# A change to a kernel

A Trainium2 kernel in raw Bass. Each change is traced through the code before it is run; then its result is given, and at the end why.

## The inputs

From the reference program:

~~~python
D_MODEL = 1024
BATCH = 1
SEQ = 256
DEPTH = 2
RET_HEADS = 4
RET_DK = 128
RET_DV = 256
RET_QK = RET_HEADS * RET_DK
RET_V = RET_HEADS * RET_DV
RET_CHUNK = 128
ROPE_BASE = 10000.0
SB_HEADS = 8
SB_DH = 64
SB_W = SB_HEADS * SB_DH
SB_BLOCK = 128
FF = ((8 * D_MODEL + 3 * 256 - 1) // (3 * 256)) * 256
NORM_EPS = 1e-6
IN_SPLITS = (RET_QK, RET_QK, RET_V, RET_V, SB_W, SB_W, SB_W, D_MODEL, D_MODEL)
IN_COLS = sum(IN_SPLITS)
HEAD_DIM = 64
MLA_HEADS = 8
MLA_Q_RANK = 256
MLA_KV_RANK = 128
MLA_NOPE = 64
MLA_ROPE = 32
MLA_V = 64
DSA_HEADS = 4
IDX_HEADS = 8
IDX_DIM = 32
DSA_TOPK_MAX = 256
DIL_CONFIGS = ((128, 1), (512, 4), (2048, 16))
DIL_HEADS = 4
MIX_WIDTH = (MLA_HEADS + DSA_HEADS + DIL_HEADS) * HEAD_DIM
ROPE_THETA = 500000.0
ROT_HEAD_DIMS = HEAD_DIM // 4
ROT_IDX_DIMS = IDX_DIM // 4
Q_BLOCK = 128
N_GROUPS = 4
EXPERTS_PER_GROUP = 8
TOP_K_IN_GROUP = 2
EXPERT_HIDDEN = 256
DEEPNORM_ALPHA = (2.0 * DEPTH) ** 0.25
DEEPNORM_BETA = (8.0 * DEPTH) ** -0.25
def setup_inputs(seed=0):
    out = dict(first_inputs(seed))
    for name, value in second_inputs(seed + 1).items():
        if name != "x":
            out[name + "_2"] = value
    return out
def setup_inputs(seed=0):
    import zlib
    import numpy as np
    out = dict(_drawn_inputs(seed))
    spreads = {}
    factors = {'mla_q_norm_2': 8.0,
     'mla_kv_norm_2': 7.293,
     'router_group_b_2': 7.055,
     'router_expert_b_2': 6.209}
    for name, (base, spread) in spreads.items():
        noise = np.random.default_rng([zlib.crc32(name.encode()), seed]).standard_normal(out[name].shape)
        drawn = base * np.exp(spread * noise) if base else spread * noise
        out[name] = __import__('jax').numpy.asarray(drawn.astype(out[name].dtype))
    for name, factor in factors.items():
        out[name] = (out[name] * factor).astype(out[name].dtype)
    return out
~~~

## The kernel

This version passes the check below. Parts that the changes do not touch are left out, as marked.

~~~python
from contextlib import ExitStack
import concourse.bass as bass
import numpy as np
from concourse import mybir
F32 = mybir.dt.float32
F32R = mybir.dt.float32r
I32 = mybir.dt.int32
U32 = mybir.dt.uint32
ALU = mybir.AluOpType
ACT = mybir.ActivationFunctionType
AX_X = mybir.AxisListType.X
P = 128
LAYERS = 2
SEQ = 256
TT = SEQ // P
D = 1024
# ... lines 17 to 42 left out
GROUPS, EXPERTS, EH = 4, 8, 256
# ... lines 44 to 53 left out
ROT_COLS = 56
MAGIC = 1.5 * 2.0 ** 23
class Turns:
    def __init__(self, seq, after=None):
# ... lines 58 to 66 left out
    def before(self, key, layer, more=0):
# ... lines 68 to 73 left out
    def __init__(self, sem, per, start=0):
        self.sem, self.per, self.start = sem, per, start
    def at(self, layer, k):
        return layer * self.per + (self.start + k)
# ... lines 78 to 143 left out
def constants():
# ... lines 145 to 154 left out
        for j0, i0, n, at in ((0, 0, SEQ, 0), (P, P, P, SEQ)):
# ... lines 156 to 158 left out
    freq, sign = [], []
# ... lines 160 to 166 left out
    return {
        "c_freq": np.tile(np.concatenate(freq).astype(np.float32), (P, 1)),
        "c_sign": f(np.tile(np.concatenate(sign), (P, 1))),
# ... lines 170 to 178 left out
def build(nc, src, out, debug=None):
# ... lines 180 to 184 left out
    with ctx:
        def sb(name, shape, dt=F32):
            return ctx.enter_context(nc.sbuf_tensor(name, shape, dt))
        def sem(name):
            return ctx.enter_context(nc.semaphore(name))
        def signal(name, per, start=0):
            return Signal(sem(name), per, start)
# ... lines 192 to 206 left out
        ring, at = sb_split("ring", [P, RING, UNIT])
        twin(ring, at, 0, RING * UNIT)
        ident = sb("ident", [P, P])
        suffix = sb("suffix", [P, P])
# ... lines 211 to 213 left out
        H = sb("H", [P, TT, D])
        xn, at = sb_split("xn", [P, TT, D])
        twin(xn, at, 0, TT * D)
        T8, at = sb_split("T8", [P, KT, SEQ])
# ... lines 218 to 222 left out
        freq = sb("freq", [P, 2, ROT_COLS])
        pos_i = sb("pos_i", [P, TT], I32)
# ... lines 225 to 228 left out
        arena, arena_base = sb_split("arena", [P, ARENA])
# ... lines 230 to 252 left out
        for buf in (rot_flat, qkT_flat, ST_flat, z_flat):
            twin_of(buf)
        gfinal = carve(D)
        rope1 = carve(TT, 256)
# ... lines 257 to 287 left out
        lng = carve(2, D)
# ... lines 289 to 293 left out
        before = carve(P)
        iota = carve(P)
        moments2_flat = carve(TT * 2 * 6)
        moments2 = moments2_flat.rearrange("p (t a n) -> p t a n", t=TT, a=2)
        mv2 = carve(TT, 2)
        rstd2 = carve(TT)
# ... lines 300 to 322 left out
        S = mqk[:, 0:6 * TRI].rearrange("p (a n) -> p a n", a=2)
# ... lines 324 to 334 left out
        hot = carve(TT, GROUPS)
# ... lines 336 to 344 left out
        ge = carve(TT, EXPERTS)
        ge2 = carve(TT, EXPERTS)
        gate_flat = carve(TT * GROUPS * EXPERTS)
        gate = gate_flat.rearrange("p (t g e) -> p t g e", t=TT, g=GROUPS)
        crank = carve(TT, GROUPS)
        rank = carve(TT)
# ... lines 351 to 353 left out
        pick = pick_flat.rearrange("p (g t n) -> p g t n", g=GROUPS, t=TT)
        pickT = carve(GROUPS, SEQ)
# ... lines 356 to 366 left out
        filled = [sem(f"filled{b}") for b in range(BANKS)]
        landed = [sem(f"landed{s}") for s in range(EXPERT_SLOTS)]
# ... lines 369 to 374 stand in the diff
        const_set = sem("const_set")
        dve_step = sem("dve_step")
        act_step = sem("act_step")
        pool_step = sem("pool_step")
        h_added = signal("h_added", 8, 1)
# ... lines 380 to 429 left out
        x_ready = signal("x_ready", 4, TT)
# ... lines 431 to 469 left out
        stat_done = signal("stat_done", 2)
        rstd_done = signal("rstd_done", 2)
        gained = signal("gained", 4)
# ... lines 473 to 475 left out
        shift_done = signal("shift_done", 1)
        gexp_done = signal("gexp_done", 1)
        diff_done = signal("diff_done", 1)
# ... lines 479 to 486 stand in the diff
        xg_low = signal("xg_low", 2 * GROUPS)
# ... lines 488 to 494 left out
        def wait_apart(eng, semaphore, count):
            eng.wait_ge(semaphore, count)
            eng.sem_inc(passed, 1)
# ... lines 498 to 569 left out
        def released(key, l, step=0):
# ... lines 571 to 598 left out
        def high_part(n, l, step=0):
# ... lines 600 to 605 left out
        def low_part(n, l, step=0):
# ... lines 607 to 617 left out
        def low_part2(n, l):
            nc.vector.wait_ge(high2_done.sem, high2_done.at(l, n + 1))
            slot = ring[:, units2[split2[n]], 0:used(split2[n])]
            nc.vector.tensor_tensor(split(slot), slot, split(high[:, n % HIGH, 0:used(split2[n])]),
                                    ALU.subtract).then_inc(low2_done.sem, 1)
# ... lines 623 to 642 left out
        def _(sp_):
# ... lines 644 to 659 left out
            def into(key):
                shape = {"gate": (8, 256), "up": (8, 256), "down": (2, 1024)}.get(
                    key[0], (4, 512) if key[0] in col else (2, 1024))
                return ring[:, units[key], :].rearrange("p (k n) -> p k n", k=shape[0])
            def wait_released(key, l):
# ... lines 665 to 675 stand in the diff
            for to, of in small:
                sp_.dma_start(to, of, allow_slow_non_contiguous=True).then_inc(const_in, 16)
            for l in range(LAYERS):
                if l > 0:
                    sp_.wait_ge(nT_act.sem, nT_act.at(l, 0))
                    sp_.wait_ge(nT_dve.sem, nT_dve.at(l, 0))
                for w, g in enumerate(("norm_mix", "norm_ffn")):
                    sp_.dma_start(gains[:, w, :], src[g][l].rearrange("(p k) -> p k", k=KT)).then_inc(gains_in.sem, 16)
                for n, key in enumerate(order):
# ... lines 685 to 692 left out
                    sp_.dma_start(into(key), source(key, l)).then_inc(landed[slot], 16)
# ... lines 694 to 797 left out
        def _(pe):
# ... lines 799 to 913 left out
            def down(p, l, step, begin=False, end=False):
                w = weights(("down", p), l, step)
                for j in range(2):
                    tile = 2 * p + j
                    pe.wait_ge(gu_done.sem, gu_done.at(l, tile + 1) + step * 4)
                    for i in range(4):
# ... lines 920 to 926 left out
                        if end and j == 1:
# ... lines 928 to 934 stand in the diff
                project("rq", l)
# ... lines 936 to 952 left out
                pe.wait_ge(rv_in.sem, rv_in.at(l, 4))
# ... lines 954 to 959 stand in the diff
                project("gr1", l)
# ... lines 961 to 1063 left out
                    fill(nc.tensor.matmul(acc[:, P:TRI], q[:, P:SEQ], k, start=True, stop=True), ("S", j, 0))
# ... lines 1065 to 1114 left out
            with pe.Fori(0, LAYERS) as l:
# ... lines 1116 to 1191 left out
                pe.wait_ge(x_ready.sem, x_ready.at(l, 2))
# ... lines 1193 to 1204 left out
                nc.tensor.matmul(acc[:, 8:12], ones[:], hot[:, 0, :], start=True, stop=False)
                fill(nc.tensor.matmul(acc[:, 8:12], ones[:], hot[:, 1, :], start=False, stop=True), ("ranks", 0))
                wait_apart(pe, npass_done.sem, npass_done.at(l, 1))
                passes = pe.value_load(npass[0:1, 0:1], min_val=1, max_val=2)
                with pe.Fori(0, 2) as ps_:
                    lp = l * 2 + ps_
# ... lines 1211 to 1217 stand in the diff
                                for t in range(TT):
                                    mm = nc.tensor.transpose(acc[:, (2 * i + t) * P:(2 * i + t + 1) * P],
                                                             pick[:, 2 * b + i, t, :], ident[:])
                            fill_p(mm, "pT", b)
                        acc = bank2(("slots", 0))
                        for g in range(GROUPS):
                            for t in range(TT):
                                mm = nc.tensor.matmul(acc[:, g * EXPERTS:(g + 1) * EXPERTS], pick[:, g, t, :],
                                                      gate[:, t, g, :], start=(t == 0), stop=(t == 1))
                        fill_p(mm, "slots")
                        pe.wait_ge(pickT_in.sem, pickT_in.at(lp, 2))
                        wait_apart(pe, gslot_in.sem, gslot_in.at(lp, 1))
                        def gate_up2(e, g):
                            pe.wait_ge(elow_done.sem, elow_done.at(lp, 2 * e + 2) + g * (2 * EXPERTS))
                            s_ = units2[("gate", 0, 0, e)]
                            w_ = [a.rearrange("p s (k n) -> p s k n", k=KT) for a in (ehigh[e % 2], slots_at(s_, 2))]
                            acc = bank2(("gu", 0, 0, e))
# ... lines 1235 to 1238 left out
                        def down2(e, g):
                            count = g * EXPERTS + e
                            pe.wait_ge(h2_done.sem, h2_done.at(lp, 1) + count)
# ... lines 1242 to 1245 left out
                            pe.wait_ge(*expert_landed("down", e, l, ps_, g))
                            w_ = slots_at(units2["down", 0, 0, e], 1)[:, 0, :]
                            pe.wait_ge(hT_in.sem, hT_in.at(lp, 1) + count)
# ... lines 1249 to 1258 left out
                        with pe.Fori(0, GROUPS) as g:
                            for b in range(2):
                                acc = bank2(("xg", 0, 0, b))
                                for k in range(4):
                                    for t in range(TT):
                                        mm = nc.tensor.matmul(acc[:, k * P:(k + 1) * P], H[:, t, 4 * b + k::8],
                                                              pick[:, bass.ds(g, 1), t, :].rearrange("p a n -> p (a n)"),
                                                              start=(t == 0), stop=(t == 1))
                                fill_p(mm, "xg", 0, b)
                            pe.wait_ge(xg_low.sem, xg_low.at(lp, 2) + g * 2)
                            gate_up2(0, g)
                            pe.wait_ge(yg_in.sem, yg_in.at(lp, 0) + g * 2)
                            for e in range(1, EXPERTS):
                                gate_up2(e, g)
                                down2(e - 1, g)
                            down2(EXPERTS - 1, g)
                        pe.wait_ge(yg_in.sem, yg_in.at(lp, 2 * GROUPS))
                        for i in range(4):
                            t, half = divmod(i, 2)
                            for g in range(GROUPS):
                                mm = nc.tensor.matmul(bank2(("sc", 0, i)), pickT[:, g, t * P:(t + 1) * P],
# ... lines 1280 to 1282 left out
                    with pe.Else():
                        pe.drain()
                        for b in range(BANKS):
                            n = sum(k[0] in PASS_KEYS and k[1] == 0 and r == b for k, (r, _) in banks2.place.items())
                            pe.sem_inc(filled[b], n)
                        pe.sem_inc(unit_read2.sem, GROUPS * (EXPERTS - 1))
        @block.scalar
        def _(act):
# ... lines 1291 to 1293 left out
            def square_sums(l, k0):
                act.wait_ge(h_added.sem, h_added.at(l, 2 * k0))
# ... lines 1296 to 1298 left out
            def norm_turned(name, l, w):
                for kp in range(4):
                    acc = content((name, kp), l)
                    for j in range(2):
                        nc.scalar.activation(split(T8[:, 2 * kp + j, :]), acc[:, j * SEQ:(j + 1) * SEQ], ACT.Copy,
                                             scale=gains[:, w, 2 * kp + j:2 * kp + j + 1]).then_inc(nT_act.sem, 1)
            def leave(key, l, to, signal_, scale=1.0):
                nc.scalar.activation(to, content(key, l), ACT.Copy, scale=scale).then_inc(signal_.sem, 1)
# ... lines 1307 to 1309 left out
            def flat(a):
                return a.rearrange("p a n -> p (a n)")
# ... lines 1312 to 1314 left out
            with act.Fori(0, LAYERS) as l:
# ... lines 1316 to 1391 left out
                def gate(p, step):
# ... lines 1393 to 1424 left out
            with act.Fori(0, LAYERS) as l:
# ... lines 1426 to 1483 left out
                for t in range(TT):
                    nc.scalar.activation(xn[:, t, :], H[:, t, :], ACT.Copy, scale=ALPHA).then_inc(resid_in.sem, 1)
# ... lines 1486 to 1491 left out
                wait_apart(act, npass_done.sem, npass_done.at(l, 1))
                passes = act.value_load(npass[0:1, 0:1], min_val=1, max_val=2)
                with act.Fori(0, 2) as ps_:
                    lp = l * 2 + ps_
                    def content_p(g, name, *key):
                        act.wait_ge(filled[banks2[(name, 0) + key]],
                                    pass_turn(name, key, l, ps_, g) + 1)
                        return bank2((name, 0) + key)
                    def expert_high(e, g):
                        for n, name in enumerate(("gate", "up")):
                            act.wait_ge(*expert_landed(name, e, l, ps_, g))
                            nc.scalar.activation(split(ehigh[e % 2][:, n, :]),
                                                 slots_at(units2[name, 0, 0, e], 1)[:, 0, :],
                                                 ACT.Copy).then_inc(ehigh_done.sem, 1)
                    def group(g, last):
                        for b in range(2):
                            nc.scalar.activation(split(flat(XG[:, 4 * b:4 * b + 4, :])),
                                                 content_p(g, "xg", 0, b), ACT.Copy).then_inc(xg_high.sem, 1)
                        for e in range(EXPERTS + 1):
# ... lines 1511 to 1514 left out
                            if e < EXPERTS:
                                acc = content_p(g, "gu", 0, e)
                                if e >= 2:
                                    act.wait_ge(h2_done.sem, h2_done.at(lp, e - 1) + g * EXPERTS)
                                nc.scalar.activation(sg[:, e % 2, :], acc[:, 0:EH],
                                                     ACT.Silu).then_inc(g2_silu.sem, 1)
                            if e >= 1:
                                acc = content_p(g, "hT", 0, e - 1)
                                nc.scalar.activation(hT[:, (e - 1) % 2, :], acc[:, 0:2 * P],
                                                     ACT.Copy).then_inc(hT_in.sem, 1)
                        for half in range(2):
                            nc.scalar.activation(
                                YG[:, bass.ds(g, 1), half * 512:(half + 1) * 512].rearrange("p a n -> p (a n)"),
                                content_p(g, "yg", 0, half), ACT.Copy).then_inc(yg_in.sem, 1)
                    with act.If(passes > ps_):
                        expert_high(0, 0)
                        nc.scalar.activation(flat(pickT[:, 0:2, :]), content_p(0, "pT", 0),
                                             ACT.Copy).then_inc(pickT_in.sem, 1)
                        with act.Fori(0, GROUPS - 1) as g:
                            group(g, False)
                        group(GROUPS - 1, True)
                    with act.Else():
                        act.drain()
                        for signal_, n in ((pickT_in, 1), (xg_high, 2 * GROUPS),
                                           (ehigh_done, 2 * GROUPS * EXPERTS), (g2_silu, GROUPS * EXPERTS),
                                           (hT_in, GROUPS * EXPERTS), (yg_in, 2 * GROUPS)):
                            act.sem_inc(signal_.sem, n)
        @block.vector
        def _(dve):
# ... lines 1544 to 1546 left out
            def normalise(l, k0):
                dve.wait_ge(sumsq.sem, sumsq.at(l, k0 + 2))
                nc.vector.tensor_scalar(stat[:, 2:4], stat[:, 0:2], 1.0 / D, EPS, ALU.mult,
                                        ALU.add).then_inc(meansq.sem, 1)
# ... lines 1551 to 1554 left out
            def norm_turned(name, l, w):
                content((name, 3), l)
                for kp in range(4):
                    acc = content((name, kp), l)
                    for j in range(2):
                        k = 2 * kp + j
                        if j == 0:
                            dve.wait_ge(nT_act.sem, nT_act.at(l, 8 * w + k + 2))
                        nc.vector.scalar_tensor_tensor(out=split(T8low[:, k, :]),
                                                       in0=acc[:, j * SEQ:(j + 1) * SEQ],
                                                       scalar=gains[:, w, k:k + 1], in1=split(T8[:, k, :]), op0=ALU.mult,
                                                       op1=ALU.subtract).then_inc(nT_dve.sem, 1)
            def leave_low(key, l, to, high_, high_signal, k, signal_):
                dve.wait_ge(high_signal.sem, high_signal.at(l, k))
                nc.vector.tensor_tensor(split(to), content(key, l)[:, 0:to.shape[1]], split(high_),
                                        ALU.subtract).then_inc(signal_.sem, 1)
            def leave(key, l, to, signal_):
                nc.vector.tensor_copy(to, content(key, l)).then_inc(signal_.sem, 1)
            def rotate(name, which, t, l):
# ... lines 1574 to 1581 left out
                nc.vector.tensor_tensor(o[:, :, 0:half], acc[:, :, half:DK],
                                        rope1[:, t, DK:DK + half].unsqueeze(1).to_broadcast([P, HR, half]), ALU.mult)
                nc.vector.tensor_tensor(o[:, :, half:DK], acc[:, :, 0:half],
                                        rope1[:, t, DK + half:2 * DK].unsqueeze(1).to_broadcast([P, HR, half]),
                                        ALU.mult).then_inc(rotated.sem, 1)
            def flat(a):
# ... lines 1588 to 1596 stand in the diff
            c3 = float(np.float32(two_pi - c1 - c2))
            n_steps = [0]
# ... lines 1599 to 1608 left out
            table(nc.vector.tensor_scalar(whole, whole, -MAGIC, None, ALU.add))
            for c in (c1, c2, c3):
                table(nc.vector.scalar_tensor_tensor(out=ang, in0=whole, scalar=-c, in1=ang, op0=ALU.mult, op1=ALU.add))
            table(nc.vector.tensor_scalar(ang, ang, -edge, edge, ALU.max, ALU.min))
            table(nc.vector.tensor_scalar(whole, ang, np.pi / 2, None, ALU.add))
# ... lines 1614 to 1619 stand in the diff
            with dve.Fori(0, LAYERS) as l:
                def low_parts(first, last):
                    for n in range(first, last + 1):
# ... lines 1623 to 1631 stand in the diff
                        rotate(name, which, t, l)
                low_parts(6, 11)
                for b in range(2):
                    leave(("kT", b), l, flat(kT[:, 2 * b:2 * b + 2, :]), kT_in)
                low_parts(12, 13)
# ... lines 1637 to 1639 left out
                for h in range(HS + 1):
# ... lines 1641 to 1645 left out
                    if h >= 1:
                        g = h - 1
                        dve.wait_ge(ln_done.sem, ln_done.at(l, g + 1))
                        nc.vector.scalar_tensor_tensor(out=sp[:, g, :], in0=z[:, g, :], scalar=0.0,
                                                       in1=lnt[:, g % 2, :], op0=ALU.max,
                                                       op1=ALU.add).then_inc(sp_done.sem, 1)
# ... lines 1652 to 1681 left out
                for h in range(HS):
                    nc.vector.tensor_tensor(z[:, h, :], z[:, h, :], content(("c", h), l)[:, 0:TRI],
                                            ALU.subtract).then_inc(logw.sem, 1)
# ... lines 1685 to 1701 left out
                for kp in range(4):
                    leave_low(("rT", kp), l, flat(retTlow[:, 2 * kp:2 * kp + 2, :]),
                              flat(retT[:, 2 * kp:2 * kp + 2, :]), rT_act, kp + 1, rT_dve)
                low_parts(27, 31)
                dve.wait_ge(gates.sem, gates.at(l, 4))
                for i in range(4):
# ... lines 1708 to 1723 stand in the diff
                        nc.vector.tensor_tensor(H[:, t, cols], content((name, i), l), H[:, t, cols],
# ... lines 1725 to 1732 stand in the diff
                            dve.wait_ge(gu_done.sem, gu_done.at(l, i - 3) + step * 4)
                        dve.wait_ge(g_silu.sem, g_silu.at(l, i + 1) + step * 4)
                        nc.vector.tensor_tensor(gu_full[:, i % 4, :], bank_of(("gu", i))[:, SEQ:2 * SEQ],
                                                silu_g[:, i % 4, :], ALU.mult).then_inc(gu_mul.sem, 1)
                first = order.index(("gate", 2))
# ... lines 1738 to 1749 left out
            dve.wait_ge(h_added.sem, h_added.at(LAYERS, 0))
            normalise(LAYERS, 0)
            dve.wait_ge(xn_done.sem, xn_done.at(LAYERS, 2))
            for t in range(TT):
                nc.vector.tensor_tensor(H[:, t, :], xn[:, t, :], gfinal, ALU.mult).then_inc(x_ready.sem, 1)
# ... lines 1755 to 1757 left out
            def leave2(key, l, to, signal_, rows=P, width=512):
                nc.vector.tensor_copy(to, content2(key, l)[0:rows, 0:width]).then_inc(signal_.sem, 1)
# ... lines 1760 to 1772 left out
            with dve.Fori(0, LAYERS) as l:
                dve.sem_clear(dve_step)
                steps = [0]
                def step(ins):
                    steps[0] += 1
                    ins.then_inc(dve_step, 1)
                    dve.wait_ge(dve_step, steps[0])
                def low_parts2(first, last):
                    for n in range(first, last + 1):
                        low_part2(n, l)
                def leave_low2(name, n):
                    content2((name, 3), l)
                    for kp in range(4):
                        dve.wait_ge(bT_high.sem, bT_high.at(l, 4 * n + kp + 1))
# ... lines 1787 to 1795 stand in the diff
                        leave2((name, t), l, U[:, t, at:at + width], u_dve, width=width)
                dve.wait_ge(u_act.sem, u_act.at(l, 2))
                rotate2(U[:, :, 800:1088].rearrange("p t (h d) -> p t h d", h=9), "idx", 1, l)
                low_parts2(4, 5)
# ... lines 1800 to 1820 left out
                for h in range(HI):
# ... lines 1822 to 1824 left out
                    for t, (lo, hi) in enumerate(((0, P), (P, TRI))):
# ... lines 1826 to 1828 left out
                        else:
                            last = nc.vector.scalar_tensor_tensor(out=score[:, lo:hi], in0=relu[:, h % 2, lo:hi],
# ... lines 1831 to 1868 left out
                for j in range(JOBS + 1):
                    if j < JOBS:
# ... lines 1871 to 1883 left out
                        else:
                            for part, lo, hi, least, start in ((0, 0, 512, 2, None), (1, 512, 768, 1, 2),
# ... lines 1886 to 1889 left out
                                dve.sem_inc(passed, 1)
# ... lines 1891 to 1903 left out
                for i in range(4):
                    g8, t = divmod(i, 2)
                    nc.vector.tensor_tensor(
                        xn[:, t, g8 * 512:(g8 + 1) * 512].rearrange("p (h d) -> p h d", h=8),
                        content2(("O", i), l).rearrange("p (h d) -> p h d", h=8),
                        rinv[:, 8 * g8:8 * g8 + 8, t:t + 1].to_broadcast([P, 8, HD]), ALU.mult).then_inc(mix_done.sem, 1)
                leave_low2("oT", 1)
                low_parts2(21, 21)
                for i in range(4):
                    t, cols = i // 2, slice(i % 2 * 512, (i % 2 + 1) * 512)
                    nc.vector.scalar_tensor_tensor(out=H[:, t, cols], in0=H[:, t, cols], scalar=ALPHA,
                                                   in1=content2(("wo", i), l), op0=ALU.mult,
                                                   op1=ALU.add).then_inc(wo_in.sem, 1)
                def layer_norm(buf, n):
                    for t in range(TT):
                        for a in range(2):
                            last = nc.vector.bn_stats(moments2[:, t, a, :], buf[:, t, a * 512:(a + 1) * 512])
                    step(last)
# ... lines 1922 to 1933 stand in the diff
                    leave2(("xT2", kp), l, flat(T8[:, 2 * kp:2 * kp + 2, :]), xT2_dve)
                acc = content2(("router", 0), l)[:, 0:128].rearrange("p (t n) -> p t n", t=TT)
                nc.vector.tensor_tensor(logit, acc[:, :, 0:36], rb.unsqueeze(1).to_broadcast([P, TT, 36]),
                                        ALU.add).then_inc(logit_in.sem, 1)
                dve.wait_ge(logit_in.sem, logit_in.at(l, 1))
                step(nc.vector.tensor_reduce(hot_max, logit[:, :, 0:GROUPS], AX_X, ALU.max))
                nc.vector.tensor_tensor(shifted, logit[:, :, 0:GROUPS],
                                        hot_max.unsqueeze(2).to_broadcast([P, TT, GROUPS]),
                                        ALU.subtract).then_inc(shift_done.sem, 1)
# ... lines 1943 to 1957 left out
                nc.vector.tensor_tensor(diff[:, 0, :], top[:, :, 1], top[:, :, 0],
                                        ALU.subtract).then_inc(diff_done.sem, 1)
                acc = content2(("ranks", 0), l)
                step(nc.vector.tensor_tensor(crank, acc[:, 0:8].rearrange("p (t g) -> p t g", t=TT), hot, ALU.mult))
                nc.vector.tensor_reduce(rank, crank, AX_X, ALU.add).then_inc(rank_ready.sem, 1)
# ... lines 1963 to 1968 stand in the diff
                step(nc.vector.tensor_copy(topf, topi))
                dve.wait_ge(gexp_done.sem, gexp_done.at(l, 1))
                dve.wait_ge(eexp_done.sem, eexp_done.at(l, 1))
                step(nc.vector.tensor_reduce(ptop[:, 0, :], gexp, AX_X, ALU.add))
                step(nc.vector.tensor_scalar(diff[:, 2, :], diff[:, 1, :], 1.0, None, ALU.add))
# ... lines 1974 to 1977 left out
                for t in range(TT):
                    nc.vector.tensor_scalar(ge[:, t, :], iota[:, 0:EXPERTS], topf[:, t, 0:1], ptop[:, 2, t:t + 1],
                                            ALU.is_equal, ALU.mult)
                    last = nc.vector.tensor_scalar(ge2[:, t, :], iota[:, 0:EXPERTS], topf[:, t, 1:2],
                                                   ptop[:, 3, t:t + 1], ALU.is_equal, ALU.mult)
                step(last)
                step(nc.vector.tensor_tensor(ge, ge, ge2, ALU.add))
                step(nc.vector.tensor_tensor(gate, ge.unsqueeze(2).to_broadcast([P, TT, GROUPS, EXPERTS]),
                                             hot.unsqueeze(3).to_broadcast([P, TT, GROUPS, EXPERTS]), ALU.mult))
                dve.wait_ge(npass_done.sem, npass_done.at(l, 1))
                passes = dve.value_load(npass[0:1, 0:1], min_val=1, max_val=2)
                with dve.Fori(0, 2) as ps_:
                    lp = l * 2 + ps_
                    def content_p(g, name, *key):
                        dve.wait_ge(filled[banks2[(name, 0) + key]], pass_turn(name, key, l, ps_, g) + 1)
                        return bank2((name, 0) + key)
                    def expert_low(e, g):
                        for n, name in enumerate(("gate", "up")):
                            dve.wait_ge(ehigh_done.sem, ehigh_done.at(lp, 2 * e + n + 1) + g * (2 * EXPERTS))
                            slot = slots_at(units2[name, 0, 0, e], 1)[:, 0, :]
                            nc.vector.tensor_tensor(split(slot), slot, split(ehigh[e % 2][:, n, :]),
                                                    ALU.subtract).then_inc(elow_done.sem, 1)
                    def group(g, last):
                        for b in range(2):
                            dve.wait_ge(xg_high.sem, xg_high.at(lp, b + 1) + g * 2)
                            nc.vector.tensor_tensor(split(flat(XGlow[:, 4 * b:4 * b + 4, :])),
                                                    content_p(g, "xg", 0, b),
                                                    split(flat(XG[:, 4 * b:4 * b + 4, :])),
                                                    ALU.subtract).then_inc(xg_low.sem, 1)
                        dve.wait_ge(gslot_in.sem, gslot_in.at(lp, 1))
                        for e in range(EXPERTS):
# ... lines 2009 to 2012 left out
                            acc = content_p(g, "gu", 0, e)
                            dve.wait_ge(g2_silu.sem, g2_silu.at(lp, e + 1) + g * EXPERTS)
                            at = g * EXPERTS + e
                            gate_ = gslot[:, at:at + 1] if isinstance(g, int) else gslot[:, bass.ds(at, 1)]
                            nc.vector.scalar_tensor_tensor(out=hh[:, e % 2, :], in0=sg[:, e % 2, :], scalar=gate_,
                                                           in1=acc[:, EH:2 * EH], op0=ALU.mult,
# ... lines 2019 to 2030 stand in the diff
                        with dve.Fori(0, GROUPS - 1) as g:
                            group(g, False)
                        group(GROUPS - 1, True)
                        dve.wait_ge(resid_in.sem, resid_in.at(l, TT))
                        for i in range(4):
                            t, cols = i // 2, slice(i % 2 * 512, (i % 2 + 1) * 512)
# ... lines 2037 to 2042 stand in the diff
                                           (elow_done, 2 * GROUPS * EXPERTS),
                                           (h2_done, GROUPS * EXPERTS), (sc_added, 4), (rank_ready, 1)):
                            dve.sem_inc(signal_.sem, n)
# ... lines 2046 to 2049 left out
        def _(pool):
# ... lines 2051 to 2059 left out
            with pool.Fori(0, LAYERS) as l:
                pool.sem_clear(pool_step)
                inverse_rms(l, 0)
                for which in range(2):
                    for t in range(TT):
                        pool.wait_ge(rotated.sem, rotated.at(l, 2 * which + t + 1))
                        nc.gpsimd.tensor_tensor(qk[:, which, t, :], qk[:, which, t, :], rot[:, t, :],
                                                ALU.add).then_inc(roped.sem, 1)
                for h in range(HS):
                    causal(h, sp_done, sp_masked, l)
                for h in range(HR):
                    wait_apart(pool, head_var.sem, head_var.at(l, h + 1))
                    nc.gpsimd.tensor_scalar(rstd[:, h, :], mv[:, h, :, 1], EPS, None, ALU.add).then_inc(pool_step, 1)
# ... lines 2073 to 2077 left out
                for i in range(4):
# ... lines 2079 to 2081 left out
                    nc.gpsimd.tensor_tensor(xn[:, t, cols], xn[:, t, cols], gs[:, t, cols],
                                            ALU.add).then_inc(merged.sem, 1)
# ... lines 2084 to 2101 left out
            def add_rotation(x, n, half, l):
# ... lines 2103 to 2106 left out
                nc.gpsimd.tensor_tensor(x[:, :, :, 0:2 * half], a, b, ALU.add).then_inc(r_add.sem, 1)
# ... lines 2108 to 2114 left out
            with pool.Fori(0, LAYERS) as l:
                add_rotation(both(800, 1088).rearrange("p t (h d) -> p t h d", h=9), 1, 4, l)
                nc.gpsimd.tensor_copy(ki4.rearrange("p t (a d) -> p t a d", a=4),
                                      both(1056, 1088).unsqueeze(2).to_broadcast([P, TT, 4, DI])).then_inc(kcopy.sem, 1)
# ... lines 2119 to 2124 left out
                nc.gpsimd.tensor_copy(mk.rearrange("p t (h d) -> p t h d", h=HM)[:, :, :, NOPE:NOPE + ROPE],
                                      both(384, 416).unsqueeze(2).to_broadcast([P, TT, HM, ROPE])).then_inc(
                                          kcopy.sem, 1)
                add_rotation(both(416, 736).rearrange("p t (h d) -> p t h d", h=5), 3, 8, l)
                nc.gpsimd.tensor_copy(kk.rearrange("p t (a d) -> p t a d", a=2),
                                      both(672, 736).unsqueeze(2).to_broadcast([P, TT, 2, HD])).then_inc(kcopy.sem, 1)
# ... lines 2131 to 2136 left out
                for n in range(2):
                    wait_apart(pool, stat_done.sem, stat_done.at(l, n + 1))
# ... lines 2139 to 2150 stand in the diff
ARENA = 27500
def kernel(**inputs):
# ... lines 2153 to 2157 left out
    src = {name: nc.dram_tensor(f"in_{name}", a.shape, mybir.dt.from_np(a.dtype), kind="ExternalInput").ap()
# ... lines 2159 to 2163 left out
~~~

## The check

Each version is built for the chip and then run in the instruction-level simulator with its race detector on. The run must end, and the outputs must be finite and agree with the reference within bounds. A version can fail by a data race, a semaphore race, a deadlock, NaN or inf, wrong values, a read of memory that it has not written, or a refusal by the build. The simulator fills memory that was never written with NaN and refuses most reads of bytes that still belong to an earlier tile.

## Change 1, to the kernel above

~~~diff
--- before.py
+++ after.py
@@ -369,6 +369,7 @@
         unit_read = signal("unit_read", len(CHUNKS) + 3 + 1 + 3 + 2 * PAIRS - 1)
         high_done = signal("high_done", len(units.place))
         low_done = signal("low_done", len(units.place))
+        first_in = sem("first_in")
         const_in = sem("const_in")
         x_in = sem("x_in")
         out_done = sem("out_done")
@@ -479,8 +480,8 @@
         eexp_done = signal("eexp_done", 1)
         rank_ready = signal("rank_ready", 3)
         npass_done = signal("npass_done", 1)
+        pick_done = signal("pick_done", 3)
         resid_in = signal("resid_in", TT)
-        pick_done = signal("pick_done", 1)
         pickT_in = signal("pickT_in", 2)
         gslot_in = signal("gslot_in", 1)
         xg_high = signal("xg_high", 2 * GROUPS)
@@ -665,11 +666,14 @@
                 sp_.wait_ge(*released(key, l))
             def on_all(row):
                 return row.rearrange("(a d) -> a d", a=1).to_broadcast([P, row.shape[0]])
+            table_small = [(freq[:, 0, :], src["c_freq"]), (freq[:, 1, :], src["c_sign"]),
+                           (pos_i[:], src["positions_2"].rearrange("b (t p) -> p (b t)", p=P)),
+                           (ident[:], src["c_ident"])]
+            for to, of in table_small:
+                sp_.dma_start(to, of, allow_slow_non_contiguous=True).then_inc(first_in, 16)
             sp_.dma_start(H[:], src["x"].rearrange("b (t p) d -> (b p) t d", p=P)).then_inc(x_in, 16)
-            small = [(ident[:], src["c_ident"]), (suffix[:], src["c_suffix"]), (rope1, src["c_rope"]),
+            small = [(suffix[:], src["c_suffix"]), (rope1, src["c_rope"]),
                      (decay, src["c_decay"])]
-            small += [(freq[:, 0, :], src["c_freq"]), (freq[:, 1, :], src["c_sign"]),
-                      (pos_i[:], src["positions_2"].rearrange("b (t p) -> p (b t)", p=P))]
             small += [(gfinal, on_all(src["norm_final"]))]
             for key in order[:2]:
                 sp_.dma_start(into(key), source(key, 0)).then_inc(landed[units[key]], 16)
@@ -928,7 +932,7 @@
                             mm.then_inc(filled[banks[("ffn", i)]], 1)
                 if not end:
                     mm.then_inc(unit_read.sem, 1)
-            pe.wait_ge(const_in, N_CONST * 16)
+            pe.wait_ge(first_in, N_FIRST * 16)
             pe.wait_ge(const_set, 1)
             with pe.Fori(0, LAYERS) as l:
                 turn_norm("nT", l, 0)
@@ -954,6 +958,7 @@
                 for h in range(HR):
                     retention_out(h, l)
                 project("rg1", l)
+                pe.wait_ge(const_in, N_CONST * 16)
                 for h in range(HS):
                     suffix_sums(h, l)
                 project("gr0", l)
@@ -1211,7 +1216,7 @@
                     def fill_p(mm, name, *key):
                         mm.then_inc(filled[banks2[(name, 0) + key]], 1)
                     with pe.If(passes > ps_):
-                        pe.wait_ge(pick_done.sem, pick_done.at(lp, 1))
+                        pe.wait_ge(pick_done.sem, pick_done.at(l, 1) + ps_)
                         for b in range(2):
                             acc = bank2(("pT", 0, b))
                             for i in range(2):
@@ -1588,9 +1593,7 @@
                 return a.rearrange("p a n -> p (a n)")
             nc.vector.memset(ones[:], 1.0)
             nc.vector.memset(minus_half[:], -0.5).then_inc(const_set, 1)
-            dve.wait_ge(x_in, 16)
-            dve.sem_inc(h_added.sem, 1)
-            dve.wait_ge(const_in, N_CONST * 16)
+            dve.wait_ge(first_in, N_FIRST * 16)
             two_pi = 2 * np.pi
             c1 = 6.28125
             c2 = float(np.float32(np.round((two_pi - c1) * 2 ** 20) / 2 ** 20))
@@ -1614,6 +1617,8 @@
             table(nc.vector.tensor_scalar(over, whole, np.pi, -two_pi, ALU.is_gt, ALU.mult))
             table(nc.vector.tensor_tensor(whole, whole, over, ALU.add))
             nc.vector.tensor_scalar(whole, whole, -edge, edge, ALU.max, ALU.min).then_inc(table_done, 1)
+            dve.wait_ge(x_in, 16)
+            dve.sem_inc(h_added.sem, 1)
             dve.wait_ge(table_done, 3)
             for t in range(TT):
                 table(nc.vector.tensor_tensor(rotation[1][:, t, :], rotation[1][:, t, :], freq[:, 1, :], ALU.mult))
@@ -1623,9 +1628,11 @@
                         low_part(n, l)
                 dve.sem_clear(dve_step)
                 normalise(l, 0)
-                low_parts(0, 2)
+                low_parts(0, 0)
                 dve.wait_ge(gains_in.sem, gains_in.at(l, 32))
                 norm_turned("nT", l, 0)
+                low_parts(1, 2)
+                dve.wait_ge(const_in, N_CONST * 16)
                 for which, name in enumerate(("rq", "rk")):
                     low_parts(*((3, 3), (4, 5))[which])
                     for t in range(TT):
@@ -1708,16 +1715,16 @@
                     t, cols = i // 2, slice(i % 2 * 512, (i % 2 + 1) * 512)
                     nc.vector.tensor_tensor(xn[:, t, cols], content(("ret", i), l), gr[:, t, cols],
                                             ALU.mult).then_inc(ret_out.sem, 1)
+                low_parts(32, 33)
                 for i in range(4):
                     t, cols = i // 2, slice(i % 2 * 512, (i % 2 + 1) * 512)
                     nc.vector.tensor_tensor(gs[:, t, cols], content(("sb", i), l), gs[:, t, cols],
                                             ALU.mult).then_inc(sb_gated.sem, 1)
-                low_parts(32, 34)
                 content(("mT", 3), l)
                 for kp in range(4):
                     leave_low(("mT", kp), l, flat(T8low[:, 2 * kp:2 * kp + 2, :]),
                               flat(T8[:, 2 * kp:2 * kp + 2, :]), mT_act, kp + 1, mT_dve)
-                low_parts(35, 37)
+                low_parts(34, 37)
                 def add_to_h(name):
                     for i in range(4):
                         t, cols = i // 2, slice(i % 2 * 512, (i % 2 + 1) * 512)
@@ -1725,8 +1732,8 @@
                                                 ALU.add).then_inc(h_added.sem, 1)
                 add_to_h("wo")
                 normalise(l, 2)
+                norm_turned("nT2", l, 1)
                 low_parts(38, 38)
-                norm_turned("nT2", l, 1)
                 def gate_times_up(p, step):
                     for i in (2 * p, 2 * p + 1):
                         if i >= 4:
@@ -1787,9 +1794,9 @@
                         nc.vector.tensor_tensor(split(flat(T8low[:, 2 * kp:2 * kp + 2, :])),
                                                 content2((name, kp), l), split(flat(T8[:, 2 * kp:2 * kp + 2, :])),
                                                 ALU.subtract).then_inc(bT_low.sem, 1)
-                low_parts2(0, 2)
+                low_parts2(0, 0)
                 leave_low2("xT", 0)
-                low_parts2(3, 3)
+                low_parts2(1, 3)
                 def chunk(name):
                     at, width = COL2[name]
                     for t in range(TT):
@@ -1922,12 +1929,17 @@
                     for t in range(TT):
                         last = nc.vector.bn_aggr(mv2[:, t, :], moments2[:, t, :, :])
                     last.then_inc(stat_done.sem, 1)
+                    dve.wait_ge(stat_done.sem, stat_done.at(l, n + 1))
+                    for t in range(TT):
+                        nc.vector.scalar_tensor_tensor(out=H[:, t, :], in0=buf[:, t, :], scalar=mv2[:, t, 0:1],
+                                                       in1=lng[:, 0, :], op0=ALU.subtract,
+                                                       op1=ALU.mult).then_inc(gained.sem, 1)
                     dve.wait_ge(rstd_done.sem, rstd_done.at(l, n + 1))
                     for t in range(TT):
-                        step(nc.vector.tensor_scalar(H[:, t, :], buf[:, t, :], mv2[:, t, 0:1], rstd2[:, t:t + 1],
-                                                     ALU.subtract, ALU.mult))
-                        nc.vector.tensor_tensor(H[:, t, :], H[:, t, :], lng[:, 0, :],
-                                                ALU.mult).then_inc(gained.sem, 1)
+                        dve.wait_ge(gained.sem, gained.at(l, 2 * n + t + 1))
+                        nc.vector.scalar_tensor_tensor(out=H[:, t, :], in0=H[:, t, :], scalar=rstd2[:, t:t + 1],
+                                                       in1=lng[:, 1, :], op0=ALU.mult,
+                                                       op1=ALU.add).then_inc(x_ready.sem, 1)
                 dve.wait_ge(wo_in.sem, wo_in.at(l, 4))
                 layer_norm(H, 0)
                 for kp in (1, 3):
@@ -1963,6 +1975,14 @@
                 step(nc.vector.tensor_reduce(npass_f[:, 0:1], acc[:, 8:12], AX_X, ALU.max))
                 step(nc.vector.tensor_scalar(npass_f[:, 1:2], npass_f[:, 0:1], SLOTS + 0.5, 1.0, ALU.is_gt, ALU.add))
                 nc.vector.tensor_copy(npass, npass_f[:, 1:2]).then_inc(npass_done.sem, 1)
+                def make_picks(done):
+                    dve.wait_ge(rank_ready.sem, rank_ready.at(l, 1) + done)
+                    for g in range(GROUPS):
+                        for t in range(TT):
+                            last = nc.vector.tensor_scalar(pick[:, g, t, :], iota, rank[:, t:t + 1],
+                                                           hot[:, t, g:g + 1], ALU.is_equal, ALU.mult)
+                    last.then_inc(pick_done.sem, 1)
+                make_picks(0)
                 for t in range(TT):
                     last = nc.vector.max_index(topi[:, t, :], top[:, t, :], sel[:, t, :])
                 step(last)
@@ -2019,12 +2039,6 @@
                                                            op1=ALU.mult).then_inc(h2_done.sem, 1)
                     with dve.If(passes > ps_):
                         expert_low(0, 0)
-                        dve.wait_ge(rank_ready.sem, rank_ready.at(l, 1) + ps_)
-                        for g in range(GROUPS):
-                            for t in range(TT):
-                                last = nc.vector.tensor_scalar(pick[:, g, t, :], iota, rank[:, t:t + 1],
-                                                               hot[:, t, g:g + 1], ALU.is_equal, ALU.mult)
-                        last.then_inc(pick_done.sem, 1)
                         nc.vector.tensor_copy(flat(pickT[:, 2:4, :]), content_p(0, "pT", 1)).then_inc(pickT_in.sem, 1)
                         nc.vector.tensor_copy(gslot, content_p(0, "slots")[:, 0:GROUPS * EXPERTS]).then_inc(
                             gslot_in.sem, 1)
@@ -2037,6 +2051,7 @@
                             nc.vector.tensor_tensor(xn[:, t, cols], content_p(0, "sc", i), xn[:, t, cols],
                                                     ALU.add).then_inc(sc_added.sem, 1)
                         nc.vector.tensor_scalar(rank, rank, -float(SLOTS), None, ALU.add).then_inc(rank_ready.sem, 1)
+                        make_picks(ps_ + 1)
                     with dve.Else():
                         dve.drain()
                         for signal_, n in ((pick_done, 1), (pickT_in, 1), (gslot_in, 1), (xg_low, 2 * GROUPS),
@@ -2139,12 +2154,9 @@
                     nc.gpsimd.tensor_scalar(rstd2, mv2[:, :, 1], LN_EPS, None, ALU.add).then_inc(ln_step, 1)
                     pool.wait_ge(ln_step, n + 1)
                     nc.gpsimd.tensor_tensor(rstd2, rstd2, minus_half[:, 0:2], ALU.pow).then_inc(rstd_done.sem, 1)
-                    for t in range(TT):
-                        pool.wait_ge(gained.sem, gained.at(l, 2 * n + t + 1))
-                        nc.gpsimd.tensor_tensor(H[:, t, :], H[:, t, :], lng[:, 1, :],
-                                                ALU.add).then_inc(x_ready.sem, 1)
                 pool.sem_clear(ln_step)
-N_CONST = 8
+N_FIRST = 4
+N_CONST = 4
 N_PARAMS = 15
 SLOTS = P
 PASS_KEYS = ("pT", "slots", "xg", "gu", "hT", "yg", "sc")
~~~

### Trace

1. The diff, hunk by hunk.
   - New semaphore `first_in`.
   - `pick_done` goes from 1 per pass to 3 per layer.
   - SP splits the constants: `freq` (twice), `pos_i` and `ident` on `first_in`; `suffix`, `rope1`, `decay` and `gfinal` on `const_in`.
   - PE starts on `first_in` and waits `const_in` before `suffix_sums`.
   - PE's pick wait becomes `pick_done.at(l, 1) + ps_`.
   - DVE starts on `first_in`; the `x_in` wait and the `h_added` increment move below the table work; the `const_in` wait moves before the `rotate` loop.
   - `low_parts` and `low_parts2` calls move around nT, sb, mT, nT2 and xT.
   - `layer_norm` becomes two `scalar_tensor_tensor` passes on DVE, and Pool loses its add of `lng[:, 1, :]`.
   - `make_picks` runs before the pass loop and at the end of each executed pass.
   - `N_FIRST = 4`, `N_CONST = 4`.

2. DMA counts. `table_small` has four entries, so `first_in` reaches 64, equal to `N_FIRST * 16`. `small` keeps suffix, rope1 and decay, then gfinal: four entries, `const_in` = 64. Before, 4 + 3 + 1 = 8 matched the old constant. Both waits ask for the full total, so the order in which DMAs land is immaterial; the Trainium skill's DMA page says that only the full count means landed.

3. Does any reader of a constant start too early? PE needs `ident` for `turn_norm`: covered by `first_in`. `suffix` belongs to `suffix_sums`, which follows the new wait. DVE's table work reads `pos_i` and `freq`, both in the first group. `rope1` is read in `rotate`, after `dve.wait_ge(const_in, N_CONST * 16)`. `gfinal` is read by DVE after its loop. The reader of `decay` is not printed. The retention scores arrive in PSUM and need an elementwise multiply by a mask, which is two-tensor work that GpSimd cannot do on PSUM; on DVE it would stand after the wait. Nothing printed contradicts this.

4. `h_added`. DVE now runs `wait_ge(x_in, 16)` and `sem_inc(h_added.sem, 1)` after its own `table_done` increment is issued and before `dve.wait_ge(table_done, 3)`. ACT's `square_sums(0, 0)` waits for 0*8+1 = 1. Could ACT block on `h_added` while DVE blocks on ACT? The increment depends only on the DMA and on DVE's own table steps; if ACT takes part in the table it must supply `table_done`, which DVE awaits only after incrementing. Either ACT order proceeds, and H is still read only after `x_in`.

5. Low-part moves. Each call range is complete: 0, 1-2, 3 and so on; 32-33, 34-37, 38; second program 0, 1-3, 4-5. So `low_done` counts keep their order. Could ACT wait for a low part that DVE now does after a wait on ACT? ACT's `high` buffer is indexed `n % HIGH`, so `high_part(n)` presumably needs low part n-HIGH. Before nT, DVE has low 0 finished, where it had 0 to 2; before mT it has 33 instead of 34; before nT2 it has 37 instead of 38; before xT it has 0 instead of 2. With two high buffers that permits ACT highs up to 2, 35, 39 and 2. ACT's order and `HIGH` are left out, so a cycle can be neither shown nor excluded in full. The opposite move, 32-33 before `gs` gating, makes DVE wait on highs 32 and 33 earlier; those follow weights whose slots PE frees through projections. No printed line makes them depend on `sb_gated`.

6. `layer_norm`, n = 0, buf = H. `stat_done` follows the last `bn_aggr`, and DVE waits `stat_done.at(l, n+1)` before reading `mv2` as scalar, as the Vector page demands for a same-engine read-after-write. Then H[t] = (H[t] - mean)*lng0, incrementing `gained` to 4l+1 and 4l+2. After `rstd_done`, DVE waits `gained.at(l, t+1)` and computes H*rstd2 + lng1. The algebra equals the old (x-mean)*rstd*g + b. Exact in-place operands have the same index; all inputs are SBUF and use the full partition range.

7. n = 1, buf = xn. `gained` reaches 4l+3 and 4l+4, matching 2n+t+1. H is now overwritten before `rstd_done`. Are old readers of H done? PE's xg matmuls precede the sc fills that DVE waited on through `content_p(0, "sc", i)`; the Trainium skill's TensorE page says matmuls complete in program order. ACT's residual copy is closed by `resid_in.at(l, TT)`, waited inside pass 0, which always runs since `min_val=1`.

8. `x_ready` still gets two increments per norm, four per layer, after the starting two that DVE itself supplies. PE's `x_ready.at(l, 2)` = 4l+4 is met by exactly the n = 0 pair. All incrementers are now on DVE. Pool's `rstd2` overwrite for n = 1 waits on `stat_done.at(l, 2)`, a later instruction of DVE's FIFO than the reads, with the router chain between. `mv2` is rewritten only after DVE saw `rstd_done`. Pool's `sem_clear(ln_step)` still comes after its own waits on that semaphore. `lng[:, 1, :]` is now read by the instruction that raises `x_ready`, so a reload gated by `x_ready` stays covered.

9. Pick counts. Layer 0: `make_picks(0)` waits `rank_ready` 1 and gives `pick_done` 1; pass 0 raises `rank_ready` to 2, `make_picks(1)` waits 2 and gives 2; pass 1 gives 3 either through `make_picks(2)` waiting 3 or through the Else `sem_inc` of both. PE waits 1, then 2. Layer 1: DVE waits 4, 5, 6; PE waits 4, 5. The Else increment follows `dve.drain()`, so it cannot overtake the prior engine increment.

10. Does `make_picks(ps_ + 1)` overwrite `pick` while PE reads it? PE reads `pick` for pT, slots and xg, all before the four sc matmul groups; DVE has consumed sc i = 3 by then. PE's next read waits `pick_done` 2. `rank` is updated by the `tensor_scalar`, and the `rank_ready` wait closes the scalar read. `hot` and `iota` do not change within the layer; `iota` is now read somewhat earlier, after `lng` and `rb` from the parameters were already used. The gate of its load, and `pick_flat`'s placement, are not printed.

11. The extra picks made after the last executed pass are never used. They are finite, and precede `layer_norm(xn, 1)` on DVE's queue, so later engines that start from `x_ready` come after them.

12. Forecast: counts, read-after-write waits and buffer reuse all close. The riskiest new access is the overwrite of `pick` at a pass end, closed by `content_p(0, "sc", i)`. The remaining doubt is a cycle between the moved low parts and ACT's unprinted order.

Verdict before the run: it passes the check (chance of passing: 82 in 100).

### Result

The version failed with a data race.

~~~text
RaceCondition: Single-core race (core 0)
WRITE(arena) without proper synchronization with prior op READ(arena) which is PE instruction #5772, but this WRITE is only synchronized with PE instructions through #5763.
Prior Instruction I-4774 :  PE Matmult out=[dt.float32@ps_set+512:[[4096, 128], [1, 8]]] in=[dt.float32@arena_set+4512:[[27500, 128], [1, 8]], dt.float32@arena_set+4608:[[27500, 128], [1, 128]]] start_tensor_calc=True stop_tensor_calc=False tile_size=(128, 128) tile_position=(0, 0) 
Current Instruction I-8214 : DVE TensorTensor wait:S[dve_step]>=37 out=[dt.float32@arena_set+4512:[[27500, 128], [1, 64]]] in=[dt.float32@arena_set+4480:[[27500, 128], [8, 2], [0, 4], [1, 8]], dt.float32@arena_set+4320:[[27500, 128], [1, 8], [0, 8]]] op=AluOpType.mult  update:S[dve_step]++1
~~~

## Trying a fix

The DVE write at arena 4512, 64 wide, is the product into `gate`. The unsynchronised read is PE #5772, the first `slots` matmul, with `gate` (4512) and `pick` (4608) as operands. DVE is synchronised only through PE #5763, likely the last `ranks` matmul; eight transposes of `pick` fill the gap to #5772. Formerly `pick_done` rose inside the pass, after `gate` was written. Now `make_picks(0)` precedes `max_index` and that product, so the PE wait on `pick_done` lets it read `gate` too early. A repair needs a PE wait raised after the write. The first `elow_done` pair of a pass follows it on DVE, and `gate_up2(0, g)` awaits that count anyway. Waiting before `slots` leaves the early picks and transposes intact and needs no new semaphore.

~~~diff
--- before.py
+++ after.py
@@ -1225,4 +1225,5 @@
                                                              pick[:, 2 * b + i, t, :], ident[:])
                             fill_p(mm, "pT", b)
+                        pe.wait_ge(elow_done.sem, elow_done.at(lp, 2))
                         acc = bank2(("slots", 0))
                         for g in range(GROUPS):
~~~

`expert_low(0, 0)` raises `elow_done` twice per executed pass, after `step` has closed the `gate` write, so the count `elow_done.at(lp, 2)` orders the read. No cycle is expected: the old picks stood behind the same call, and PE waited on them. The skipped pass already keeps the count. What remains is an unprinted reload or buffer gate that relied on the old order of picks, norm or low parts and that this fault may have hidden. Chance of passing: 82 in 100.

The patched version passed the check.

The run confirms the added order; the patched version was not run on a chip. The patch cures the fault but adds more order than needed: `slots` also waits for ACT's `expert_high(0, 0)` and DVE's `expert_low(0, 0)`, as it did before the change. The `xg` matmuls already waited for both through `pickT_in`. The message does not name #5763; the eight printed transposes between the last `ranks` matmul and `slots` fit #5764 to #5771.

## Why change 1 failed

The deciding rule comes from the Trainium skill's architecture page: engines run in parallel and only semaphores order them. Before the change, `gate` was finished inside `step(...)` and the picks followed it in the pass, so the increment of `pick_done` also told PE that `gate` had been written. A chip would be harmed, since PE could multiply by old or unwritten gates (not run).

The trace in hindsight. Steps 9 and 10 left out the deciding question. Step 9 recounted `pick_done` as numbers, and step 10 followed `pick`, `rank`, `hot` and `iota`, but neither asked what else the old increment had published. The `slots` matmul has two operands, and `gate[:, t, g, :]` was never traced. The printed code showed the fault: `make_picks(0)` stands before `step(nc.vector.tensor_tensor(gate, ...))`, and no PE wait between `pick_done` and the matmul names anything later on DVE.

Step 12's "counts, read-after-write waits and buffer reuse all close" is therefore false: the counts close, but PE's read of `gate` waits for no write of it. Step 12 also named the overwrite of `pick` at a pass end as the riskiest new access and left only the low-part cycle as a doubt. The patched version passed with both unchanged.

Step 8 holds: Pool waits for the `stat_done` increment on a DVE compute instruction later than the reads of `rstd2`, and the router chain orders them too. The instructions that read `rstd2` raise `x_ready`, PE waits for `x_ready.at(l, 2)`, and DVE waits for PE's router result before the second norm.

To carry over. When a producer and its semaphore increment move earlier on an engine, list every buffer that readers behind the matching wait use, and check that each one's last write still precedes the increment or is covered by another wait of the reader.
